# A change to a kernel

A Trainium2 kernel in raw Bass. Each change is traced through the code before it is run; then its result is given, and at the end why.

## The inputs

From the reference program:

~~~python
D_MODEL = 1024
BATCH = 1
SEQ = 512
DEPTH = 1
CHUNK = 64
EPS = 1e-6
ROPE_THETA = 10000.0
N_BRANCH = 3
D_BRANCH = 1024
MLSTM_HEADS = 4
MLSTM_HD = 256
D_MLSTM = MLSTM_HEADS * MLSTM_HD
CONV_W = 4
MLSTM_F_BIAS = 3.0
DSA_HEADS = 8
DSA_HD = 128
D_DSA = DSA_HEADS * DSA_HD
IDX_HEADS = 8
IDX_HD = 64
DSA_TOPK = 256
Q_BLOCK = 128
N_MEM = 256
MEM_HEADS = 4
MEM_HD = 256
D_MEM = MEM_HEADS * MEM_HD
SPLITS = (2 * D_MLSTM, D_MLSTM, 2 * MLSTM_HEADS, D_MLSTM, D_MLSTM,
          D_DSA, D_DSA, D_DSA, D_DSA, IDX_HEADS * IDX_HD, IDX_HD, IDX_HEADS,
          D_MEM, D_MEM, N_BRANCH * D_MODEL)
D_IN = (2 * D_MLSTM + D_MLSTM + 2 * MLSTM_HEADS + D_MLSTM + D_MLSTM
        + 4 * D_DSA + IDX_HEADS * IDX_HD + IDX_HD + IDX_HEADS
        + 2 * D_MEM + N_BRANCH * D_MODEL)
kernel_name = 'hybrid_mlstm_dsa_memxattn_block'
_drawn_inputs = setup_inputs
def setup_inputs(seed: int = 0) -> dict:
    key = jax.random.key(seed)
    ks = jax.random.split(key, 18)
    f32 = jnp.float32
    nrm = lambda k, shape, scale: jax.random.normal(k, shape, f32) * scale
    gain = lambda k, shape: 1.0 + 0.02 * jax.random.normal(k, shape, f32)
    x = jax.random.normal(ks[0], (BATCH, SEQ, D_MODEL), f32)
    mem = jax.random.normal(ks[1], (BATCH, N_MEM, D_MODEL), f32)
    offsets = jax.random.randint(ks[2], (BATCH, 1), 0, 1024, dtype=jnp.int32)
    positions = offsets + jnp.arange(SEQ, dtype=jnp.int32)[None, :]
    gate_off = jnp.array([0.0, MLSTM_F_BIAS], f32)[None, :, None]
    return {
        'x': x,
        'mem': mem,
        'positions': positions,
        'norm_g': gain(ks[3], (DEPTH, D_MODEL)),
        'mem_norm_g': gain(ks[4], (DEPTH, D_MODEL)),
        'w_in': nrm(ks[5], (DEPTH, D_MODEL, D_IN), D_MODEL ** -0.5),
        'conv_w': nrm(ks[6], (DEPTH, CONV_W, 2 * D_MLSTM), CONV_W ** -0.5),
        'conv_b': nrm(ks[7], (DEPTH, 2 * D_MLSTM), 0.01),
        'mlstm_gate_b': gate_off + nrm(ks[8], (DEPTH, 2, MLSTM_HEADS), 0.1),
        'mlstm_norm_g': gain(ks[9], (DEPTH, MLSTM_HEADS, MLSTM_HD)),
        'dsa_q_norm_g': gain(ks[10], (DEPTH, DSA_HD)),
        'dsa_k_norm_g': gain(ks[11], (DEPTH, DSA_HD)),
        'mem_q_norm_g': gain(ks[12], (DEPTH, MEM_HD)),
        'mem_k_norm_g': gain(ks[13], (DEPTH, MEM_HD)),
        'w_mem_kv': nrm(ks[14], (DEPTH, D_MODEL, 2 * D_MEM), D_MODEL ** -0.5),
        'w_branch': nrm(ks[15], (DEPTH, N_BRANCH, D_BRANCH, D_MODEL), D_BRANCH ** -0.5),
        'w_out': nrm(ks[16], (DEPTH, D_MODEL, D_MODEL), D_MODEL ** -0.5),
    }
def setup_inputs(seed=0):
    import zlib
    import numpy as np
    out = dict(_drawn_inputs(seed))
    spreads = {}
    factors = {'norm_g': 6.448,
     'mem_norm_g': 8.0,
     'conv_b': 8.0,
     'mlstm_norm_g': 8.0,
     'dsa_q_norm_g': 8.0,
     'dsa_k_norm_g': 8.0,
     'mem_q_norm_g': 8.0,
     'mem_k_norm_g': 8.0}
    for name, (base, spread) in spreads.items():
        noise = np.random.default_rng([zlib.crc32(name.encode()), seed]).standard_normal(out[name].shape)
        drawn = base * np.exp(spread * noise) if base else spread * noise
        out[name] = __import__('jax').numpy.asarray(drawn.astype(out[name].dtype))
    for name, factor in factors.items():
        out[name] = (out[name] * factor).astype(out[name].dtype)
    return out
~~~

## The kernel

This version passes the check below. Parts that the changes do not touch are left out, as marked.

~~~python
from contextlib import ExitStack
import numpy as np
import concourse.bass as bass
from concourse import mybir
F32 = mybir.dt.float32
F32R = mybir.dt.float32r
I32 = mybir.dt.int32
ALU = mybir.AluOpType
ACT = mybir.ActivationFunctionType
AX = mybir.AxisListType.X
P = 128
S = 512
# ... lines 13 to 15 left out
KH = KT // 2
# ... lines 17 to 26 left out
A_HEADS, A_HD = 4, 256
# ... lines 28 to 37 left out
OPERANDS, PRODUCTS = 11, 7
# ... lines 39 to 43 left out
C_OA = C_IF + 2 * A_HEADS
# ... lines 45 to 50 left out
I_COLS = I_HD + I_HEADS + 2 * A_HEADS
# ... lines 52 to 66 left out
class Panels:
    def __init__(self):
        self.panel, self.loads, self.uses = 0, 0, [0, 0, 0, 0]
    def take(self, panels, loads, banks):
# ... lines 71 to 73 left out
        self.uses = [u + b for u, b in zip(self.uses, banks)]
# ... lines 75 to 85 left out
AS = _plan.take(0, 0, (A_HEADS,) * 4)
GA = _plan.take(4, 8, (4,) * 4)
# ... lines 88 to 106 left out
def hybrid_block(nc, x, mem, positions, norm_g, mem_norm_g, w_in, conv_w, conv_b, mlstm_gate_b,
# ... lines 108 to 110 left out
    with ctx:
        def sb(name, shape, dt=F32):
            return ctx.enter_context(nc.sbuf_tensor(name, shape, dt))
        def sem(name):
            return ctx.enter_context(nc.semaphore(name))
        hT_hi = sb("hT_hi", [P, KT, S], F32R)
        hT_lo = sb("hT_lo", [P, KT, S], F32R)
        w_raw = sb("w_raw", [P, 2, KH, S])
        w_hi = sb("w_hi", [P, 2, KH, S], F32R)
        w_hi_at = nc.sbuf_base - 4 * 2 * KH * S
        w_lo = sb("w_lo", [P, 2, KH, S], F32R)
# ... lines 122 to 128 left out
        pick = sb("pick", [A_HEADS, A_HEADS, P])
# ... lines 130 to 143 left out
        maxrow = sig[0:A_HEADS, 1, :]
# ... lines 145 to 180 left out
        rows = merged[0:A_HEADS, 0:2048].rearrange("p (r n) -> p r n", r=4)
# ... lines 182 to 222 left out
        w_flat = [w[:, :, :, :].rearrange("p h k n -> p h (k n)") for w in (w_raw, w_hi, w_lo)]
# ... lines 224 to 230 left out
        u_first = merged[:, 3072:3840].rearrange("p (t n) -> p t n", t=2)
        u_second = w_lo_f32[:, :].rearrange("p (t n) -> p t n", t=2)[:, :, 1536:1920]
        u_fifth = yF[:, 3072:3840].rearrange("p (t n) -> p t n", t=2)
# ... lines 234 to 242 left out
        gcols = small[:, 108:140].rearrange("p (k h t) -> p k h t", k=2, h=A_HEADS)
# ... lines 244 to 246 left out
        gate_b = small[0:A_HEADS, 188:190]
# ... lines 248 to 253 left out
        banks = [ctx.enter_context(nc.psum_tensor(f"proj{b}", [P, S], F32)) for b in range(4)]
# ... lines 255 to 263 left out
        w_landed, idx2_landed = [sem("w_landed0"), sem("w_landed1")], sem("idx2_landed")
        w_hi_done, w_lo_done, w_used = sem("w_hi_done"), sem("w_lo_done"), sem("w_used")
# ... lines 266 to 293 left out
        a_vhigh, a_qkhigh, a_qklow, a_athigh, a_atlow = (sem("a_vhigh"), sem("a_qkhigh"), sem("a_qklow"),
                                                         sem("a_athigh"), sem("a_atlow"))
        a_vlow, a_half = sem("a_vlow"), sem("a_half")
        raw_landed = {slot: sem(f"raw_{slot}_landed") for slot in "abcdef"}
        op_high, op_low, op_used, u_done = sem("op_high"), sem("op_low"), sem("op_used"), sem("u_done")
        t_done, u_saved, u_added, u_read = sem("t_done"), sem("u_saved"), sem("u_added"), sem("u_read")
# ... lines 300 to 333 left out
        def _(sp):
            def load(p, parts):
                for kh in range(2):
                    sp.wait_ge(w_lo_done, p * 2 + (kh - 1))
                    at = 0
                    for w, c0, n in parts:
                        sp.dma_start(w_raw[:, kh, :, at:at + n], w_cols(w, kh * KH, c0, n)).then_inc(w_landed[kh], 16)
                        at += n
            def load_half(p, w, c0, kh):
                sp.wait_ge(w_lo_done, p * 2 + kh - 1)
                sp.dma_start(w_raw[:, kh], w_cols(w, kh * KH, c0, 512)).then_inc(w_landed[kh], 16)
# ... lines 345 to 351 left out
            def load_piece(j, c0):
                kh, k0, k1 = PIECES[j]
                sp.dma_start(w_raw[:, kh, k0:k1, :], wkv[(kh * KH + k0) * P:(kh * KH + k1) * P, c0:c0 + 512]
                             .rearrange("(k p) n -> p k n", p=P))\
                    .then_inc(w_landed[kh] if j in LAST_PIECES else piece_landed[j], 16)
# ... lines 357 to 366 left out
            sp.wait_ge(w_lo_done, 1)
# ... lines 368 to 410 left out
            def load_head(h, first, last):
                left = [(h * A_HD + C_OA, A_HD), (h * A_HD + C_ZA, P)]
                right = [(h * A_HD + (C_ZA + P), P), (h * A_HD + C_VA, A_HD)]
                sp.wait_ge(op_low, h * OPERANDS + 1)
                raw_half(raw_e, "e", h * A_HD + C_KA, 0)
                if first:
                    sp.wait_ge(proj_done[3], GB[2][3] + 4)
                sp.wait_ge(op_low, h * OPERANDS + 2)
                raw_half(raw_f, "f", h * A_HD + C_KA, 1)
                raw_block(raw_a, "a", left, 0)
                raw_block(raw_b, "b", right, 0)
                if first:
                    sp.wait_ge(g_merged, 8)
                    sp.dma_start(merged_kept, merged[:, :]).then_inc(kept, 16)
                    sp.wait_ge(kept, 16)
                raw_block(raw_c, "c", left, 1)
                raw_block(raw_d, "d", right, 1)
                if not last:
                    sp.wait_ge(op_low, h * OPERANDS + 3)
                    raw_half(raw_e, "e", h * A_HD + (C_QA + A_HD), 0)
                    sp.wait_ge(op_low, h * OPERANDS + 4)
                    raw_half(raw_f, "f", h * A_HD + (C_QA + A_HD), 1)
            sp.wait_ge(w_lo_done, 2 * (GB[0] + 4))
            load_queries(0, True)
            load_head(0, True, False)
            with sp.Fori(1, A_HEADS - 1) as h:
                load_head(h, False, False)
            load_head(A_HEADS - 1, False, True)
            last = (A_HEADS - 1) * OPERANDS
            sp.wait_ge(t_done, 4 * A_HEADS)
            sp.wait_ge(op_low, last + 8)
            load_half_of = [(wi, C_GATE, 256), (wb[0], 0, 256)]
            for kh in range(2):
                if kh:
                    sp.wait_ge(op_low, last + 10)
                for i, (w, c0, n) in enumerate(load_half_of):
                    sp.dma_start(w_raw[:, kh, :, i * 256:(i + 1) * 256], w_cols(w, kh * KH, c0, n)).then_inc(w_landed[kh], 16)
            sp.wait_ge(op_low, last + OPERANDS)
            sp.wait_ge(u_done, 2 * PRODUCTS * A_HEADS)
            sp.wait_ge(u_added, 6 * A_HEADS)
            sp.dma_start(merged[:, :], merged_kept).then_inc(kept_back, 16)
            with sp.Fori(1, 4) as j:
                load(j + GA[0], [(wi, j * 256 + C_GATE, 256), (wb[0], j * 256, 256)])
            sp.wait_ge(ys_lo, 3 * KT)
            for t in range(TT):
                sp.dma_start(x_in[:, t], x[0, t * P:(t + 1) * P, :]).then_inc(x_again, 16)
            with sp.Fori(0, 2) as c:
                load(c + OUT[0], [(wo, c * 512, 512)])
            for c in range(2):
                for t in range(TT):
                    sp.wait_ge(bank_empty[t], OUT[2][t] + c + 1)
                    sp.dma_start(out[0, t * P:(t + 1) * P, c * 512:(c + 1) * 512],
                                 x_in[:, t, c * 512:(c + 1) * 512]).then_inc(out_sent, 16)
            sp.wait_ge(out_sent, 16 * 2 * TT)
        @block.tensor
        def _(pe):
            mm, turn = nc.tensor.matmul, nc.tensor.transpose
            def products(ps, lhs, rhs, k0, first, last, before_k=None, mid=()):
                for k in range(KH):
                    if k == KH // 2:
                        for hook in mid:
                            hook()
                    if before_k is not None:
                        for before in before_k[k]:
                            pe.wait_ge(*before)
                    for j, (a, b) in enumerate(((0, 0), (0, 1), (1, 0))):
                        ins = mm(ps, lhs[a](k, k0), rhs[b](k, k0), start=(first and k == 0 and j == 0),
                                 stop=(last and k == KH - 1 and j == 2))
                return ins
            def panel(p, blocks, hooks=None):
                hooks = hooks or {}
                slot = 0
                for kh in range(2):
                    pe.wait_ge(w_lo_done, p * 2 + (kh + 1))
                    for n, (b, used, lhs, rhs, width, before) in enumerate(blocks):
                        for hook in hooks.get(slot, ()):
                            hook()
                        slot += 1
# ... lines 489 to 492 left out
                        ins = products(banks[b][:, 0:width], lhs(kh), rhs(kh), kh * KH, kh == 0, kh == 1,
# ... lines 494 to 498 left out
            def w_as_lhs(c0):
                return lambda kh: [lambda k, k0, w=w: w[:, kh, k, c0:c0 + P] for w in (w_hi, w_lo)]
            def w_as_rhs(n):
                return lambda kh: [lambda k, k0, w=w: w[:, kh, k, 0:n] for w in (w_hi, w_lo)]
# ... lines 503 to 539 left out
            def gates_to_rows():
                pe.wait_ge(gate_steps, 1)
                pe.wait_ge(xT_lo, 12)
                for kind in range(2):
                    for t in range(TT):
                        ins = turn(att[kind][0:A_HEADS, t * P:(t + 1) * P],
                                   ifr[:, t, kind * A_HEADS:(kind + 1) * A_HEADS], ident[:, :])
# ... lines 547 to 582 left out
            def kv_panel(i, hooks, by_piece=(None, None)):
                p = KV_PANEL[i]
                for kh in range(2):
                    if by_piece[kh] is None:
                        pe.wait_ge(w_lo_done, 2 * p + kh + 1)
                    for m in range(MT):
# ... lines 589 to 594 left out
                        ins = products(banks[b][:, :], tokens(memT, m)(kh), w_as_rhs(512)(kh), kh * KH, kh == 0, kh == 1,
# ... lines 596 to 609 left out
            def first_products(m, k0, k1, waits):
                for k in range(k0, k1):
                    for wait in waits.get(k, ()):
                        pe.wait_ge(*wait)
                    for j, (a, b) in enumerate(((0, 0), (0, 1), (1, 0))):
                        ins = mm(banks[m][:, :], memT[a][:, k, m * P:(m + 1) * P], (w_hi, w_lo)[b][:, k // KH, k % KH, :],
# ... lines 616 to 621 left out
            first_products(0, 2, 4, {2: [(w_first_lo, 3), (xT_lo, 1)], 3: [(w_lo_done, 1)]})
            turn_tile(3)
            first_products(1, 2, 4, {2: [(xT_lo, 2)]}).then_inc(w_used, 1)
            first_products(0, 4, 8, {4: [(w_first_lo, 4), (xT_lo, 3)], 6: [(w_lo_done, 2)]}).then_inc(proj_done[0], 1)
            first_products(1, 4, 8, {4: [(xT_lo, 4)]}).then_inc(proj_done[1], 1)
            kv_panel(1, {}, ([[(w_first_lo, 5)], [], [(w_lo_done, 3)], []], None))
# ... lines 628 to 632 left out
            for kh in range(2):
                pe.wait_ge(xT_lo, 11 + kh)
                ins = products(banks[NARROW_BANK][0:I_COLS, :],
# ... lines 636 to 641 left out
            for t in range(1, TT):
                b = IDX_BANKS[t]
                for kh in range(2):
                    pe.wait_ge(w_lo_done, 2 * IDX_PANEL + kh + 1)
# ... lines 646 to 649 left out
                    ins = products(banks[b][:, :], tokens(hT, t)(kh), w_as_rhs(512)(kh), kh * KH, kh == 0, kh == 1,
# ... lines 651 to 659 left out
            def gates_to_columns():
                pe.wait_ge(gate_steps, 6)
                pe.wait_ge(km_ready, 1)
                for kind in range(2):
                    for t in range(TT):
                        c = (kind * TT + t) * A_HEADS
                        ins = turn(att[0][:, c:c + A_HEADS], rows[:, kind, t * P:(t + 1) * P],
                                   ident[0:A_HEADS, 0:A_HEADS])
# ... lines 668 to 720 left out
            def m_body(h, first, last):
# ... lines 722 to 760 left out
            def b_body(h, first, last):
# ... lines 762 to 793 left out
            a_st_bank = (att[1][:, 0:S], banks[0][:, 0:S - P], banks[1][:, 0:2 * P], banks[1][:, 2 * P:3 * P])
# ... lines 795 to 805 left out
            def a_numerators(h):
                pe.wait_ge(a_atlow, h * 4 + 4)
                pe.wait_ge(a_vlow, h * 2 + 2)
# ... lines 809 to 823 left out
            def queries_keys(h, first):
                for c in range(2):
                    for kh in range(2):
# ... lines 827 to 829 left out
                        for e in range(2):
# ... lines 831 to 838 left out
                            for k in range(KH):
                                for j, (a, b_) in enumerate(((0, 0), (0, 1), (1, 0))):
                                    ins = mm(banks[b][:, :], w[a][:, k, e * P:(e + 1) * P], hT[b_][:, kh * KH + k, :],
# ... lines 842 to 854 left out
            first_pair, second_pair, last_pair = (banks[0], banks[1]), (banks[2], banks[3]), (att[2], att[3])
            def unit_product(h, i, lhs, to, start, before):
# ... lines 857 to 859 left out
                for t in range(2):
# ... lines 861 to 866 left out
                    ins.then_inc(u_done, 1)
# ... lines 868 to 879 left out
            def a_body(h, first, last):
                queries_keys(h, first)
                unit(h, first)
            turns_of(pe, None, A_HEADS, 0, a_body)
            g = A_HEADS - 1
            pe.wait_ge(a_atd, 4 * A_HEADS)
            pe.wait_ge(u_added, 6 * A_HEADS)
            gated(GA, 0, (0, 1, 2, 3), y_split(3), {1: [lambda: a_numerators(g)], 4: [lambda: a_turn_h(g)]})
            with pe.Fori(1, 4) as j:
                gated(GA, j, (2, 3, 0, 1), None)
# ... lines 890 to 893 left out
        def _(act):
            A_ = nc.scalar.activation
            steps = Steps(act, act_step)
            def split_hi(p, kh, loads, n, before=None):
                act.wait_ge(w_landed[kh], loads * 16)
# ... lines 899 to 902 left out
                A_(w_hi[:, kh, :, 0:n], w_raw[:, kh, :, 0:n], ACT.Copy).then_inc(w_hi_done, 1)
            def split_y(src, tiles=range(KT)):
                for k in tiles:
                    A_(y_hi[:, k, :], src[:, k * S:(k + 1) * S], ACT.Copy).then_inc(ys_hi, 1)
# ... lines 907 to 916 left out
            def mem_high(n):
# ... lines 918 to 924 left out
                for k in range(4):
# ... lines 926 to 929 left out
                    ins = A_(memT_hi[:, kk, i * P:(i + 1) * P], turn_bank(n, k)[:, k * P:(k + 1) * P], ACT.Copy,
                             scale=memg_col[:, kk:kk + 1])
                ins.then_inc(mem_hi, 1)
            def high(n):
# ... lines 934 to 936 left out
                A_(hT_hi[:, half * 4:half * 4 + 4, c * P:(c + 1) * P],
                   att[TURN_BANK[n]][:, :].rearrange("p (k n) -> p k n", k=4), ACT.Copy).then_inc(xT_hi, 1)
            def piece_high(j):
                kh, k0, k1 = PIECES[j]
                if j in LAST_PIECES:
                    act.wait_ge(w_landed[kh], LAST_PIECES[j])
# ... lines 943 to 946 left out
                A_(w_hi[:, kh, k0:k1, :], w_raw[:, kh, k0:k1, :], ACT.Copy)\
                    .then_inc(w_hi_done if j in LAST_PIECES else w_first_hi, 1)
# ... lines 949 to 955 left out
            def kv_evac(i, m):
# ... lines 957 to 960 left out
                if i < 2:
                    A_(km_raw[:, m * D + i * 512:m * D + (i + 1) * 512], banks[b][:, :], ACT.Copy, scale=xrs[:, m:m + 1])\
                        .then_inc(bank_empty[b], 1)
                else:
                    if i == 2 and m == 0:
                        act.wait_ge(x_turned, 12)
                    A_(vm[:, m, (i - 2) * 512:(i - 1) * 512], banks[b][:, :], ACT.Copy, scale=xrs[:, m:m + 1])\
# ... lines 968 to 970 left out
            A_(scratch[:, 0:1], memg_rows[0:1, 0:1], ACT.Copy)
# ... lines 972 to 1005 left out
            A_(idx2_hi, idx2_raw, ACT.Copy).then_inc(idx2_hi_done, 1)
# ... lines 1007 to 1015 left out
            A_(kiF, banks[NARROW_BANK][0:I_COLS, :], ACT.Copy).then_inc(bank_empty[NARROW_BANK], 1)
            def q_highs(t):
                act.wait_ge(qi_rotated, t + 1)
                A_(q_pair[t][:, :, 0].bitcast(F32R), qi_rot[:, t].rearrange("p (h n) -> p h n", h=I_HEADS), ACT.Copy)\
                    .then_inc(q_high, 1)
            def idx_copy(f):
                n = (2, 3, 4, 5, 6, 7, 0, 1)[f]
                act.wait_ge(idx_turned, n + 1)
                A_(idxT[f], att[(3, 0, 3, 3, 3, 3, 1, 2)[f]][:, :], ACT.Copy).then_inc(idx_copied, 1)
            def gate_copies():
                act.wait_ge(ki_turned, 1)
                k4 = att[3][:, 0:TT * I_COLS].rearrange("p (t n) -> p t n", t=TT)
                A_(wi8, k4[:, :, I_HD:I_HD + I_HEADS], ACT.Copy, scale=float(np.float32(I_HEADS ** -0.5)))
                A_(ifr, k4[:, :, I_HD + I_HEADS:I_COLS], ACT.Copy).then_inc(gate_steps, 1)
            def k_highs():
                act.wait_ge(ki_rotated, 1)
                for d in range(2):
                    ins = A_(k_pair[:, :, 0, d].bitcast(F32R), ki_rot, ACT.Copy)
# ... lines 1034 to 1080 left out
            def m_probs_high(h):
                for g in range(2):
                    act.wait_ge(m_pturned, h * 2 + (g + 1))
                    A_(m_pT[0][:, :, g * 2 * P:(g + 1) * 2 * P],
                       att[3 - 3 * g][:, :].rearrange("p (m n) -> p m n", m=MT), ACT.Copy).then_inc(m_phigh, 1)
            def m_evac(h, first):
                for e in range(2):
# ... lines 1088 to 1091 left out
                    A_(m_qh[:, e, :], banks[e][:, :], ACT.Copy, scale=gqk[:, e:e + 1])
                    A_(m_qfull[:, e, :], banks[e][:, :], ACT.Copy, scale=gqk[:, e:e + 1])
                    ins = A_(m_sq[:, e, :], banks[e][:, :], ACT.Square)
                    ins.then_inc(bank_empty[e], 1)
                for e in range(2):
# ... lines 1097 to 1100 left out
                    A_(m_zs[:, e, :], banks[b][:, :], ACT.Silu).then_inc(bank_empty[b], 1)
            def m_body(h, first, last):
                p = h + MS[0]
                split_hi(p, 1, h * 2 + (MS[1] + 2), 512, (3, h + MS[2][3]))
                if first:
                    for g in range(M_HEADS):
                        act.wait_ge(km_turned, g + 1)
                        A_(km_hi[:, g * 512:(g + 1) * 512], att[g][:, :], ACT.Copy)
                    act.wait_ge(km_turned, M_HEADS)
                    for g in range(M_HEADS):
                        A_(km_full[:, g * 512:(g + 1) * 512], att[g][:, :], ACT.Copy).then_inc(km_ready, 1)
                else:
                    m_exps(h - 1)
                if last:
# ... lines 1115 to 1117 left out
                if last:
# ... lines 1119 to 1132 left out
            def b_raw_copies(h, first):
                for t in range(TT):
# ... lines 1135 to 1140 left out
                    A_(b_raw[:, t, :], banks[t][:, 0:384], ACT.Copy).then_inc(bank_empty[t], 1)
# ... lines 1142 to 1147 left out
            def b_values_high(h):
                act.wait_ge(bank_empty[3], h + (BS[2][3] + 1))
                A_(b_vh, b_raw[:, :, 2 * P:3 * P], ACT.Copy).then_inc(b_vhigh, 1)
            def b_probs_high(h):
                ph = b_pT[0][:, :].rearrange("p (b n) -> p b n", n=P)
                for t in range(TT):
                    act.wait_ge(b_pturned, h * 4 + (t + 1))
                    A_(ph[:, t:4 * t + 1:3, :],
                       att[(t + 2) % 4][:, 0:(t + 1) * P].rearrange("p (s n) -> p s n", n=P), ACT.Copy)\
                        .then_inc(b_phigh, 1)
            def b_body(h, first, last):
# ... lines 1159 to 1174 left out
                if last:
# ... lines 1176 to 1181 left out
                A_(b_zs, banks[0][:, :], ACT.Silu).then_inc(bank_empty[0], 1)
# ... lines 1183 to 1185 left out
                A_(sig[:, 0], banks[1][:, :], ACT.Sigmoid).then_inc(bank_empty[1], 1)
                act.wait_ge(b_turned, h * 2 + 1)
                A_(b_qT[0][:, :], att[0][:, :], ACT.Copy).then_inc(b_qhigh, 1)
                act.wait_ge(b_turned, h * 2 + 2)
                A_(b_kT[0][:, :], att[1][:, :], ACT.Copy).then_inc(b_khigh, 1)
            turns_of(act, steps, B_HEADS, 0, b_body)
            def gates(sec, j, n, to):
                for b in range(2):
# ... lines 1194 to 1196 left out
                    A_(to[b], banks[b][:, :], ACT.Sigmoid).then_inc(bank_empty[b], 1)
# ... lines 1198 to 1224 left out
            def operand_high(n, h, first=False):
                if n < 4:
                    act.wait_ge(raw_landed["ef"[n % 2]], h * 64 + 32 * (n // 2 + 1))
                elif n in (4, 5, 8):
                    act.wait_ge(raw_landed["acxxd"[n - 4]], h * 32 + 32)
                else:
                    act.wait_ge(t_done, h * 4 + {6: 1, 7: 2, 9: 3, 10: 4}[n])
                if n == 0:
                    act.wait_ge(*((w_used, GB[0] + 4) if first else (u_done, h * 14 - 2)))
                elif n == 1:
                    act.wait_ge(*((proj_done[3], GB[2][3] + 4) if first else (u_done, h * 14)))
                elif n == 2:
                    act.wait_ge(*((b_y, B_HEADS) if first else (u_done, h * 14 - 4)))
                elif n in (3, 5):
                    act.wait_ge(op_used, h * 2 + (1 if n == 3 else 2))
                elif n == 4:
                    act.wait_ge(proj_done[1], h + (AS[2][1] + 1))
                elif n == 6:
                    act.wait_ge(proj_done[3], h + (AS[2][3] + 1))
                else:
                    act.wait_ge(u_done, h * 14 + 2 * (n - 6))
                A_(operand(op_hi, n), raw_of(n, first), ACT.Copy).then_inc(op_high, 1)
            operand_high(0, 0, True)
            gates(GB, 3, 3, gb_sig)
            def second_half_gates(h):
                for t in range(2):
                    act.wait_ge(u_done, h * 14 + (t + 13))
                    A_(a_oz[:, 2 + t, 0:P], last_half[t][:, A_HD:UNIT_N], ACT.Silu)
                act.wait_ge(a_ozd, h * 2 + 1)
                for t in range(2):
                    A_(a_o[:, t], last_half[t][:, 0:A_HD], ACT.Sigmoid).then_inc(u_read, 1)
            last_half = (att[2], att[3])
# ... lines 1257 to 1262 left out
            def a_finish(h):
                for e in range(2):
                    act.wait_ge(a_turned, h * 2 + (e + 1))
                    A_(yF[:, bass.ds(h * (2 * S) + e * S, S)], att[e][:, :], ACT.Copy, scale=hg[:, e:e + 1]).then_inc(a_y, 1)
# ... lines 1267 to 1270 left out
            def a_weights(h):
                act.wait_ge(a_md_done, h + 1)
                for s in range(TT):
                    ins = A_(a_w[:, st_off(s):st_off(s) + P], a_md[:, s, :], ACT.Exp, bias=hcol[:, 0, s:s + 1])
                    if s < TT - 1:
                        A_(a_w[:, st_off(s) + P:st_off(s + 1)], att[0][:, (s + 1) * P:S], ACT.Exp,
                           bias=hcol[:, 0, s:s + 1])
                ins.then_inc(a_wdone, 1)
            def a_weights_high(h):
                for s in range(TT):
                    act.wait_ge(a_atd, h * 4 + (s + 1))
                    at = slice(st_off(s), st_off(s + 1))
                    A_(a_ath[:, at], a_w[:, at], ACT.Copy).then_inc(a_athigh, 1)
            def unit_save(h, i, src, dst, nth):
                for t in range(2):
                    act.wait_ge(u_done, h * 14 + (2 * i + t + 1))
                    A_(dst[:, t], src[t][:, 0:UNIT_N], ACT.Copy).then_inc(u_saved, 1)
            def a_body(h, first, last):
                operand_high(1, h, first)
                if first:
                    act.wait_ge(s_made, 1)
                    act.wait_ge(proj_done[2], GB[2][2] + 4)
                    for f in range(4):
                        A_(s_parts[0][:, f], s_full[f], ACT.Copy).then_inc(s_high, 1)
                else:
                    second_half_gates(h - 1)
                    act.wait_ge(u_read, h * 2)
                    A_(scratch[:, 1:2], a_o[0:1, 0, 0:1], ACT.Copy).then_inc(a_half, 1)
                operand_high(2, h, first)
                operand_high(3, h, first)
                if not first:
                    a_norm(h - 1)
                operand_high(4, h, first)
                silu_of(0, h)
                silu_of(1, h)
                operand_high(5, h, first)
# ... lines 1307 to 1314 stand in the diff
                else:
                    act.wait_ge(a_turned, h * 2)
                for b in range(4):
# ... lines 1318 to 1349 stand in the diff
            act.wait_ge(u_done, 2 * PRODUCTS * A_HEADS)
            second_half_gates(g)
            act.wait_ge(u_read, 2 * A_HEADS)
            A_(scratch[:, 1:2], a_o[0:1, 0, 0:1], ACT.Copy).then_inc(a_half, 1)
            act.wait_ge(w_landed[1], (GA[1] + 2) * 16)
            A_(w_hi[:, 1], w_raw[:, 1], ACT.Copy).then_inc(w_hi_done, 1)
            split_y(yF, range(0, 4))
            a_norm(g)
            split_y(yF, range(4, 6))
            a_finish(g)
            act.wait_ge(a_y, 2 * A_HEADS)
            split_y(yF, range(6, KT))
            split_hi(GA[0] + 1, 0, GA[1] + 4, 512)
            ga_sig = [sig[:, 0], sig[:, 1]]
            gates(GA, 0, 4, ga_sig)
            def split_merged():
                act.wait_ge(g_merged, 14)
                act.wait_ge(proj_done[3], OUT[2][3])
                split_y(merged, range(KT - 2))
            with act.Fori(1, 3) as j:
                gb_body(GA, j, j + 4, j * 2 + (GA[1] + 4), ga_sig)
                gates(GA, j, j + 4, ga_sig)
            gb_body(GA, 3, 7, OUT[1] + 1, ga_sig)
            split_merged()
            gates(GA, 3, 7, ga_sig)
            act.wait_ge(g_merged, 16)
            split_y(merged, range(KT - 2, KT))
            split_hi(OUT[0], 1, OUT[1] + 1, 512, (1, OUT[2][1]))
            split_hi(OUT[0] + 1, 0, OUT[1] + 2, 512)
            split_hi(OUT[0] + 1, 1, OUT[1] + 2, 512, (3, OUT[2][3] + 1))
        @block.vector
        def _(dve):
            V = nc.vector
            steps = Steps(dve, dve_step)
            then = steps.then
            def split_lo(p, kh, n):
                dve.wait_ge(w_hi_done, p * 2 + (kh + 1))
                V.tensor_tensor(w_lo[:, kh, :, 0:n], w_raw[:, kh, :, 0:n], w_hi[:, kh, :, 0:n].bitcast(F32),
                                ALU.subtract).then_inc(w_lo_done, 1)
            def split_y(src, times, tiles=range(KT)):
                for k in tiles:
                    dve.wait_ge(ys_hi, (times - 1) * KT + k + 1)
                    V.tensor_tensor(y_lo[:, k, :], src[:, k * S:(k + 1) * S], y_hi[:, k, :].bitcast(F32),
                                    ALU.subtract).then_inc(ys_lo, 1)
# ... lines 1394 to 1406 left out
            def mem_low(n):
# ... lines 1408 to 1412 left out
                for k in range(4):
# ... lines 1414 to 1417 left out
                    ins = V.scalar_tensor_tensor(memT_lo[:, kk, i * P:(i + 1) * P],
                                                 turn_bank(n, k)[:, k * P:(k + 1) * P],
                                                 memg_col[:, kk:kk + 1],
                                                 memT_hi[:, kk, i * P:(i + 1) * P].bitcast(F32), ALU.mult, ALU.subtract)
                ins.then_inc(xT_lo, 1)
            def low(n):
# ... lines 1424 to 1427 left out
                V.tensor_tensor(hT_lo[at], att[TURN_BANK[n]][:, :].rearrange("p (k n) -> p k n", k=4),
                                hT_hi[at].bitcast(F32), ALU.subtract).then_inc(xT_lo, 1)
            def piece_low(j):
                kh, k0, k1 = PIECES[j]
                if j in LAST_PIECES:
                    dve.wait_ge(w_hi_done, 1 + sorted(LAST_PIECES).index(j))
                elif j:
                    dve.wait_ge(w_first_hi, pieces_to(j) - 1)
                V.tensor_tensor(w_lo[:, kh, k0:k1, :], w_raw[:, kh, k0:k1, :], w_hi[:, kh, k0:k1, :].bitcast(F32),
                                ALU.subtract).then_inc(w_lo_done if j in LAST_PIECES else w_first_lo, 1)
# ... lines 1438 to 1441 left out
            then(V.tensor_copy(w_hi[:, 0, 0:1, :], w_raw[:, 0, 0:1, :]))
# ... lines 1443 to 1487 left out
            V.tensor_tensor(idx2_lo, idx2_raw, idx2_hi.bitcast(F32), ALU.subtract).then_inc(idx2_lo_done, 1)
# ... lines 1489 to 1515 left out
            def join(a, b, heads):
                a4 = a.rearrange("p (h two d) -> p h two d", h=heads, two=2)
                b4 = b.rearrange("p (h two d) -> p h two d", h=heads, two=2)
                V.tensor_tensor(a4[:, :, 0], a4[:, :, 0], b4[:, :, 1], ALU.subtract)
                return V.tensor_tensor(a4[:, :, 1], a4[:, :, 1], b4[:, :, 0], ALU.add)
            def rotate_queries(t):
# ... lines 1522 to 1525 left out
                ins = rotate(a, qi_b, banks[b][:, :], cos32[:, t], sin32[:, t], I_HEADS)
# ... lines 1527 to 1529 left out
            def q_lows(t):
                dve.wait_ge(q_high, t + 1)
                V.tensor_tensor(q_pair[t][:, :, 1], qi_rot[:, t].rearrange("p (h n) -> p h n", h=I_HEADS),
                                q_pair[t][:, :, 0], ALU.subtract).then_inc(q_low, 1)
            def rotate_keys():
# ... lines 1535 to 1541 left out
                V.tensor_tensor(a[:, :, 0:h], a[:, :, 0:h], b[:, :, h:], ALU.subtract)
                V.tensor_tensor(a[:, :, h:], a[:, :, h:], b[:, :, 0:h], ALU.add).then_inc(ki_rotated, 1)
            def k_lows():
                dve.wait_ge(k_high, 1)
                for d in range(2):
                    ins = V.tensor_tensor(k_pair[:, :, 1, d], ki_rot, k_pair[:, :, 0, d], ALU.subtract)
                ins.then_inc(k_low, 1)
            def gate_in():
                dve.wait_ge(gate_steps, 2)
                dve.wait_ge(small_landed, 16 * 3)
                then(V.tensor_scalar(rows[:, 0], att[0][0:A_HEADS, :], gate_b[:, 0:1], None, ALU.add))
                V.tensor_scalar(rows[:, 1], att[1][0:A_HEADS, :], gate_b[:, 1:2], None, ALU.add).then_inc(gate_steps, 1)
                dve.wait_ge(gate_steps, 3)
                V.scalar_tensor_tensor(rows[:, 2], rows[:, 1], -1.0, rows[:, 1], ALU.mult, ALU.max).then_inc(gate_steps, 1)
            def gate_scans():
                dve.wait_ge(gate_steps, 5)
                then(V.scalar_tensor_tensor(rows[:, 1], rows[:, 1], 0.0, rows[:, 3], ALU.min, ALU.subtract))
                then(V.memset(rows[:, 2], 1.0))
                then(V.tensor_tensor_scan(rows[:, 3], rows[:, 2], rows[:, 1], 0.0, ALU.mult, ALU.add))
                then(V.tensor_tensor(rows[:, 0], rows[:, 0], rows[:, 3], ALU.subtract))
# ... lines 1562 to 1620 left out
            def m_probs(h):
                for g in range(2):
                    dve.wait_ge(m_phigh, h * 2 + (g + 1))
                    ph, pl = [p[:, :, g * 2 * P:(g + 1) * 2 * P] for p in m_pT]
                    V.tensor_tensor(pl, att[3 - 3 * g][:, :].rearrange("p (m n) -> p m n", m=MT), ph.bitcast(F32),
                                    ALU.subtract).then_inc(m_pcopied, 1)
# ... lines 1627 to 1632 left out
            def m_body(h, first, last):
# ... lines 1634 to 1639 left out
                tile = 1 if first else 2 if last else 3
# ... lines 1641 to 1646 left out
                split_lo(p + 1, 0, 384 if last else 512)
# ... lines 1648 to 1652 left out
                else:
                    dve.wait_ge(gate_steps, 7)
                    V.tensor_copy(gcols, att[0][:, 0:2 * TT * A_HEADS]
                                  .rearrange("p (k t h) -> p k h t", k=2, t=TT)).then_inc(gate_steps, 1)
                    dve.wait_ge(tabs_ready, 8)
                for r in range(6 if first else 5 if last else 3):
                    top_round(tile)
                if last:
# ... lines 1661 to 1683 left out
            def b_probs(h):
                for t in range(TT):
# ... lines 1686 to 1688 left out
                    V.tensor_tensor(pl, att[(t + 2) % 4][:, 0:(t + 1) * P].rearrange("p (s n) -> p s n", n=P),
                                    ph.bitcast(F32), ALU.subtract).then_inc(b_pcopied, 1)
# ... lines 1691 to 1709 left out
            def b_body(h, first, last):
# ... lines 1711 to 1736 left out
                split_lo(p + 2, 0, 512 if last else 384)
                dve.wait_ge(b_qhigh, h + 1)
                V.tensor_tensor(b_qT[1][:, :], att[0][:, :], b_qT[0][:, :].bitcast(F32), ALU.subtract).then_inc(b_qcopied, 1)
                dve.wait_ge(b_khigh, h + 1)
                V.tensor_tensor(b_kT[1][:, :], att[1][:, :], b_kT[0][:, :].bitcast(F32), ALU.subtract).then_inc(b_kcopied, 1)
                dve.wait_ge(b_vhigh, h + 1)
                V.tensor_tensor(b_vl, b_raw[:, :, 2 * P:3 * P], b_vh.bitcast(F32), ALU.subtract).then_inc(b_vlow, 1)
# ... lines 1744 to 1747 left out
                V.tensor_tensor(merged[:, bass.ds(h * S, S)], banks[2][:, :], sig[:, 0], ALU.mult)\
# ... lines 1749 to 1753 left out
            def gb_merge(sec, j, n, to):
                for b in range(2):
                    dve.wait_ge(bank_empty[b], j + (sec[2][b] + 1))
                    dve.wait_ge(proj_done[2 + b], j + (sec[2][2 + b] + 1))
                    V.tensor_tensor(to[b], banks[2 + b][:, :], to[b], ALU.mult).then_inc(bank_empty[2 + b], 1)
# ... lines 1759 to 1786 left out
            def operand_low(n, h, first=False):
                dve.wait_ge(op_high, h * OPERANDS + (n + 1))
                V.tensor_tensor(operand(op_lo, n), raw_of(n, first), operand(op_hi, n).bitcast(F32), ALU.subtract)\
                    .then_inc(op_low, 1)
            operand_low(0, 0, True)
            gb_merge(GB, 3, 3, gb_sig)
            def a_conv_of(b, h):
# ... lines 1794 to 1796 left out
                u, acc = banks[b], a_conv[:, b % 2, :]
# ... lines 1798 to 1808 left out
            def a_load_params(h, first):
                if not first:
                    dve.wait_ge(a_y, h * 2)
                V.tensor_copy(hcol, gcols.rearrange("p k h t -> p k (h t)")[:, :, bass.ds(h * TT, TT)])
                V.tensor_copy(pick[:, 0, :], pick.rearrange("p h n -> p (h n)")[:, bass.ds(h * P, P)])
                V.tensor_copy(hg, cols[:, bass.ds(h * 2 + 80, 2)]).then_inc(a_params, 1)
# ... lines 1815 to 1824 left out
            def a_variance(h):
                dve.wait_ge(a_norm_steps, h * 5 + 2)
                V.tensor_scalar(a_ss, a_ss, 1.0 / A_HD, EPS, ALU.mult, ALU.add).then_inc(a_norm_steps, 1)
            def a_gated(h):
                dve.wait_ge(a_norm_steps, h * 5 + 4)
                V.tensor_tensor(a_s, a_ri, a_den, ALU.mult).then_inc(a_norm_steps, 1)
                dve.wait_ge(a_norm_steps, h * 5 + 5)
                dve.wait_ge(a_ozd, h * 2 + 2)
                for t in range(TT):
                    V.scalar_tensor_tensor(a_hn[:, t, :], att[t][:, 0:A_HD], a_s[:, t:t + 1], a_oz[:, t, :],
                                           ALU.mult, ALU.mult).then_inc(a_hnd, 1)
            def a_spread_mask(h):
                dve.wait_ge(a_spread, h + 1)
                dve.wait_ge(a_qk, h * 4 + 3)
                V.tensor_tensor(a_md, att[0][:, :].rearrange("p (t n) -> p t n", t=TT),
                                causal[:, :].unsqueeze(1).to_broadcast([P, TT, P]), ALU.add).then_inc(a_md_done, 1)
            def unit_add(h, i, src, buf, nth):
                dve.wait_ge(u_saved, h * 6 + nth)
                for t in range(2):
                    dve.wait_ge(u_done, h * 14 + (2 * i + t + 1))
                    V.tensor_tensor(buf[:, t], src[t][:, 0:UNIT_N], buf[:, t], ALU.add).then_inc(u_added, 1)
            def values_low(h, half, src):
                dve.wait_ge(a_vhigh, h * 2 + (half + 1))
                V.tensor_tensor(a_vl[:, 2 * half:2 * half + 2], src[:, :, P:UNIT_N],
                                a_vh[:, 2 * half:2 * half + 2, 0:A_HD].bitcast(F32), ALU.subtract).then_inc(a_vlow, 1)
            def a_body(h, first, last):
                a_conv_params(h)
                operand_low(1, h, first)
                if first:
                    for f in range(4):
                        dve.wait_ge(s_high, f + 1)
                        V.tensor_tensor(s_parts[1][:, f], s_full[f], s_parts[0][:, f].bitcast(F32), ALU.subtract)\
                            .then_inc(s_low, 1)
                    dve.wait_ge(gate_steps, 9)
                    dve.wait_ge(s_low, 4)
                    V.tensor_copy(a_vh[:, :, A_HD:A_HD + 2], ones[:, :].unsqueeze(1).to_broadcast([P, TT, 2])).then_inc(ones_set, 1)
                operand_low(2, h, first)
# ... lines 1862 to 1881 stand in the diff
                for b in range(4):
                    src = (a_qT if b < 2 else a_kT)[:, b % 2, :]
                    hi = a_qh[:, b * S:(b + 1) * S] if b < 2 else a_kh[b - 2][:, :]
                    V.tensor_tensor((a_ql if b < 2 else a_kl)[:, b % 2 * S:(b % 2 + 1) * S], src, hi.bitcast(F32),
                                    ALU.subtract).then_inc(a_qklow, 1)
# ... lines 1887 to 1906 stand in the diff
                    V.tensor_tensor(a_atl[:, at], a_w[:, at], a_ath[:, at].bitcast(F32), ALU.subtract).then_inc(a_atlow, 1)
            turns_of(dve, steps, A_HEADS, A_PER, a_body)
            g = A_HEADS - 1
            split_lo(GA[0], 1, 512)
            split_y(yF, 3, range(0, 4))
            a_denominators(g)
            a_variance(g)
            a_gated(g)
            split_y(yF, 3, range(4, KT))
            split_lo(GA[0] + 1, 0, 512)
            dve.wait_ge(kept_back, 16)
            ga_sig = [sig[:, 0], sig[:, 1]]
            gb_merge(GA, 0, 4, ga_sig)
            with dve.Fori(1, 3) as j:
                gb_body(GA, j, j + 4, ga_sig)
            gb_body(GA, 3, 7, ga_sig, lambda: split_y(merged, 4, range(KT - 2)))
            split_y(merged, 4, range(KT - 2, KT))
            split_lo(OUT[0], 1, 512)
            split_lo(OUT[0] + 1, 0, 512)
            dve.wait_ge(x_again, 16 * TT)
            for c in range(2):
                for t in range(TT):
                    dve.wait_ge(proj_done[t], OUT[2][t] + c + 1)
                    o = x_in[:, t, c * 512:(c + 1) * 512]
                    V.tensor_tensor(o, banks[t][:, :], o, ALU.add).then_inc(bank_empty[t], 1)
                if c == 0:
                    split_lo(OUT[0] + 1, 1, 512)
        @block.gpsimd
        def _(pool):
            G = nc.gpsimd
            steps = Steps(pool, pool_step)
            steps.then(G.memset(ident[:, :], 0.0))
            G.affine_select(out=ident[:, :], in_=ident[:, :], compare_op=ALU.not_equal, fill=1.0, base=0,
                            pattern=[[-1, P]], channel_multiplier=1).then_inc(ident_set, 1)
            G.memset(causal[:, :], 0.0)
# ... lines 1942 to 1944 left out
            G.affine_select(out=pick[:, :, :], in_=pick[:, :, :], compare_op=ALU.not_equal, fill=-1.0, base=0,
                            pattern=[[-1, A_HEADS], [0, P]], channel_multiplier=1).then_inc(consts, 1)
# ... lines 1947 to 1962 left out
            G.tensor_tensor(km_lo, km_full, km_hi[:, :].bitcast(F32), ALU.subtract).then_inc(km_low, 1)
            with pool.Fori(0, M_HEADS) as h:
                pool.wait_ge(bank_empty[1], h + (MS[2][1] + 1))
                G.tensor_tensor(m_sq[:, 0, :], m_sq[:, 0, :], m_sq[:, 1, :], ALU.add).then_inc(m_added, 1)
                G.tensor_tensor(m_ql, m_qfull, m_qh.bitcast(F32), ALU.subtract).then_inc(m_qlow, 1)
# ... lines 1968 to 1973 left out
                G.tensor_tensor(m_v[1], m_vfull, m_v[0].bitcast(F32), ALU.subtract).then_inc(m_vcopied, 1)
# ... lines 1975 to 1991 left out
            steps.then(G.tensor_tensor(s_full[0], s_full[2], s_full[0], ALU.subtract))
            steps.then(G.tensor_tensor(s_full[2], s_full[1], s_full[2], ALU.subtract))
            G.tensor_tensor(s_full[3], s_full[3], s_full[2], ALU.subtract).then_inc(s_made, 1)
            def a_gate(h, half):
                pool.wait_ge(a_half, h * 2 + (half + 1))
                oz = a_oz[:, 2 * half:2 * half + 2]
                G.tensor_tensor(oz, a_o, oz, ALU.mult).then_inc(a_ozd, 1)
            def weight_sums(h):
                pool.wait_ge(raw_landed["b"], h * 32 + 32)
                pool.wait_ge(op_low, h * OPERANDS + 5)
                G.tensor_tensor(raw_a, raw_b, raw_a, ALU.subtract).then_inc(t_done, 1)
                pool.wait_ge(raw_landed["d"], h * 32 + 32)
                pool.wait_ge(op_low, h * OPERANDS + 7)
                G.tensor_tensor(raw_a, raw_d, raw_a, ALU.subtract).then_inc(t_done, 1)
                G.tensor_tensor(raw_b, raw_d, raw_b, ALU.subtract).then_inc(t_done, 1)
                pool.wait_ge(t_done, h * 4 + 2)
                G.tensor_tensor(raw_c, raw_c, raw_a, ALU.subtract).then_inc(t_done, 1)
            weight_sums(0)
            a_gate(0, 0)
            with pool.Fori(1, A_HEADS) as h:
# ... lines 2012 to 2015 left out
            a_gate(A_HEADS - 1, 1)
            a_powers(A_HEADS - 1)
# ... lines 2018 to 2021 left out
def kernel(**inputs):
# ... lines 2023 to 2032 left out
    narrow = np.concatenate([w[:, C_KI:C_KI + I_HD + I_HEADS], w[:, C_IF:C_IF + 2 * A_HEADS]], axis=1)
# ... lines 2034 to 2040 left out
~~~

## The check

Each version is built for the chip and then run in the instruction-level simulator with its race detector on. The run must end, and the outputs must be finite and agree with the reference within bounds. A version can fail by a data race, a semaphore race, a deadlock, NaN or inf, wrong values, a read of memory that it has not written, or a refusal by the build. The simulator fills memory that was never written with NaN and refuses most reads of bytes that still belong to an earlier tile.

## Change 1, to the kernel above

~~~diff
--- before.py
+++ after.py
@@ -1307,8 +1307,12 @@
                 if not first:
                     a_finish(h - 1)
                 operand_high(6, h, first)
+                unit_save(h, 0, last_half, u_first, 0)
+                operand_high(7, h)
                 silu_of(2, h)
                 silu_of(3, h)
+                operand_high(8, h)
+                unit_save(h, 2, (banks[2], banks[3]), u_fifth, 1)
                 act.wait_ge(a_qk, h * 4 + 4)
                 if first:
                     act.wait_ge(s_low, 4)
@@ -1318,32 +1322,28 @@
                     src = (a_qT if b < 2 else a_kT)[:, b % 2, :]
                     dst = a_qh[:, b * S:(b + 1) * S] if b < 2 else a_kh[b - 2][:, :]
                     A_(dst, src, ACT.Copy).then_inc(a_qkhigh, 1)
-                unit_save(h, 0, last_half, u_first, 0)
-                operand_high(7, h)
-                operand_high(8, h)
+                operand_high(9, h)
+                unit_save(h, 3, last_half, u_second, 2)
                 a_weights(h)
-                unit_save(h, 2, (banks[2], banks[3]), u_fifth, 1)
-                operand_high(9, h)
+                operand_high(10, h)
                 act.wait_ge(u_added, h * 6 + 2)
                 if not first:
                     act.wait_ge(a_ozd, h * 2)
                     act.wait_ge(a_hnd, h * 4)
                 A_(a_o, u_first[:, :, 0:A_HD], ACT.Sigmoid)
                 A_(a_oz[:, 0:2, 0:P], u_first[:, :, A_HD:UNIT_N], ACT.Silu)
-                unit_save(h, 3, last_half, u_second, 2)
-                operand_high(10, h)
+                if last:
+                    act.wait_ge(w_landed[0], (GA[1] + 2) * 16)
+                    act.wait_ge(u_done, h * 14 + 12)
+                    A_(w_hi[:, 0], w_raw[:, 0], ACT.Copy).then_inc(w_hi_done, 1)
+                else:
+                    operand_high(0, h + 1)
                 for half, src in ((0, u_second), (1, u_fifth)):
                     act.wait_ge(u_added, h * 6 + (4 + 2 * half))
                     A_(a_vh[:, 2 * half:2 * half + 2, 0:A_HD], src[:, :, P:UNIT_N], ACT.Copy).then_inc(a_vhigh, 1)
                     ins = A_(a_oz[:, 2 * half:2 * half + 2, P:A_HD], src[:, :, 0:P], ACT.Silu)
                     if half == 0:
                         ins.then_inc(a_half, 1)
-                if last:
-                    act.wait_ge(w_landed[0], (GA[1] + 2) * 16)
-                    act.wait_ge(u_done, h * 14 + 12)
-                    A_(w_hi[:, 0], w_raw[:, 0], ACT.Copy).then_inc(w_hi_done, 1)
-                else:
-                    operand_high(0, h + 1)
                 a_weights_high(h)
             turns_of(act, steps, A_HEADS, 0, a_body)
             g = A_HEADS - 1
@@ -1862,20 +1862,19 @@
                 operand_low(3, h, first)
                 if not first:
                     a_denominators(h - 1)
+                    a_variance(h - 1)
                 a_conv_of(0, h)
                 if not first:
-                    a_variance(h - 1)
+                    a_gated(h - 1)
                 a_conv_of(1, h)
-                if not first:
-                    a_gated(h - 1)
                 operand_low(4, h, first)
                 operand_low(5, h, first)
+                a_load_params(h, first)
                 operand_low(6, h, first)
                 a_conv_of(2, h)
                 a_conv_of(3, h)
-                a_load_params(h, first)
+                operand_low(7, h)
                 a_spread_mask(h)
-                operand_low(7, h)
                 operand_low(8, h)
                 unit_add(h, 1, (banks[0], banks[1]), u_first, 2)
                 dve.wait_ge(a_qkhigh, h * 4 + 4)
@@ -1887,20 +1886,20 @@
                 operand_low(9, h)
                 unit_add(h, 4, (banks[2], banks[3]), u_second, 6)
                 operand_low(10, h)
-                values_low(h, 0, u_second)
                 unit_add(h, 5, (att[2], att[3]), u_fifth, 4)
-                values_low(h, 1, u_fifth)
-                if last:
-                    dve.wait_ge(w_hi_done, 2 * GA[0] + 1)
-                    V.tensor_tensor(w_lo[:, 0], w_raw[:, 0], w_hi[:, 0].bitcast(F32), ALU.subtract).then_inc(w_lo_done, 1)
-                else:
-                    operand_low(0, h + 1)
                 dve.wait_ge(a_wdone, h + 1)
                 for s in range(TT):
                     dve.wait_ge(a_st, h * 4 + (1, 2, 4, 4)[s])
                     at = slice(st_off(s), st_off(s + 1))
                     src = (att[1][:, 0:S], banks[0][:, 0:S - P], banks[1][:, 0:2 * P], banks[1][:, 2 * P:3 * P])[s]
                     V.scalar_tensor_tensor(a_w[:, at], src, A_HD ** -0.5, a_w[:, at], ALU.mult, ALU.mult).then_inc(a_atd, 1)
+                if last:
+                    dve.wait_ge(w_hi_done, 2 * GA[0] + 1)
+                    V.tensor_tensor(w_lo[:, 0], w_raw[:, 0], w_hi[:, 0].bitcast(F32), ALU.subtract).then_inc(w_lo_done, 1)
+                else:
+                    operand_low(0, h + 1)
+                values_low(h, 0, u_second)
+                values_low(h, 1, u_fifth)
                 for s in range(TT):
                     dve.wait_ge(a_athigh, h * 4 + (s + 1))
                     at = slice(st_off(s), st_off(s + 1))
~~~

### Trace

1. The hunks, in order.
   - ACT, lines 1307 on: `unit_save(h, 0, ...)` (att[2], att[3] into `u_first`) and `operand_high(7)` move before `silu_of(2)`. `operand_high(8)` and `unit_save(h, 2, ...)` (banks[2], banks[3] into `u_fifth`) move before the `a_qk` wait.
   - ACT, lines 1318 on: `operand_high(9)` and `unit_save(h, 3, ...)` (`u_second`) move before `a_weights`, and `operand_high(10)` moves up. The `if last` copy into `w_hi[:, 0]`, or `operand_high(0, h + 1)`, moves before the `a_vh` copies that read `u_second` and `u_fifth`.
   - DVE, lines 1862 on: `a_variance`, `a_gated`, `a_load_params` and `operand_low(7)` move earlier.
   - DVE, lines 1887 on: the `a_w` products (`a_atd`) move up. The `if last` write of `w_lo[:, 0]`, or `operand_low(0, h + 1)`, now precedes both `values_low` calls.

2. Do the `u_saved` and `u_added` counts still name the same events? ACT saves 0, 2, 3 in that order, giving 2, 4, 6 at h = 0, 8, 10, 12 at h = 1 and 20, 22, 24 at h = 3. DVE adds 1, 4, 5, waiting for `u_saved` 2, 6, 4 plus 6h. Both orders are unchanged, so the counts stand.

3. Can ACT stall on the earlier save 0 and operand 7? Both need `u_done` h*14+2, product 0. `operand_high(6)` and `operand_low(6)` precede them, and DVE goes on to convs 2 and 3 without needing silu 2 or 3 by any printed line. `a_spread_mask` needs `a_qk` h*4+3; it now follows `operand_low(7)`, whose high part is issued before `silu_of(2)`. No cycle appears in those lines.

4. Save 2 now needs `u_done` h*14+6 before `a_qkhigh` is produced. A cycle would need TensorE to put the scores before product 2. The body of `unit` is left out, so that order is not settled here.

5. DVE's earlier calls: `a_load_params(h)` waits `a_y` 2h, which `a_finish(h-1)` gives before `operand_high(6)`; `operand_low(5)` sits ahead of it on DVE. The wait is inside the function and travels with it, so `hg` is not overwritten under `a_finish`. `a_gated(h-1)` carries its waits on `a_norm_steps` and `a_ozd`, fed by ACT work that comes before `silu_of(0)`.

6. Which bytes is `u_second`? `w_lo_f32[:, :].rearrange("p (t n) -> p t n", t=2)[:, :, 1536:1920]`. `w_lo` is `[P, 2, KH, S]`. Since the name points to a float32 alias on the bytes of `w_lo`, whose definition line is left out, each half is 4*512 = 2048 columns and t is the half. So `u_second[:, 0]` is columns 1536 to 1919 of `w_lo[:, 0]`, inside its k = 3 row of 512.

7. For h = 0, 1, 2 the moved call is `operand_low(0, h + 1)`. The operand views are left out; the slice starting at 1536 suggests they end there (4*384 = 1536), but this is not shown.

8. For h = 3 the moved line is `V.tensor_tensor(w_lo[:, 0], w_raw[:, 0], w_hi[:, 0].bitcast(F32), ALU.subtract)`, covering all 2048 columns, hence `u_second[:, 0]`. In the old order `values_low(h, 0, u_second)` came first on DVE and waited `a_vhigh` 7, so both ACT's and DVE's reads of `u_second` for `a_vh` and `a_vl` were over. Now neither precedes the write.

9. Does any other wait hold the write back from ACT's reads? The write waits `w_hi_done` 2*GA[0]+1. ACT raises that in `A_(w_hi[:, 0], w_raw[:, 0], ACT.Copy).then_inc(w_hi_done, 1)`, now ahead of `A_(a_vh[...], src[:, :, P:UNIT_N])` and `A_(a_oz[..., P:A_HD], src[:, :, 0:P])`. DVE's earlier waits, `a_wdone` 4 and `a_st` up to 16, follow `a_weights` and TensorE's scores, neither of which follows these reads. ACT's reads wait only `u_added` 22, long since given. As the Trainium skill's overview says, engines run in parallel and order only through semaphores. So ACT's reads and DVE's overwrite are released by the same copy, with nothing between them.

10. The values are also lost. `values_low(3, 0, u_second)` follows the overwrite on DVE, so for t = 0 it subtracts `a_vh` from low parts of the `C_GATE` and `wb[0]` weights. So the values of `u_second[:, 0]` that head 3's `a_vl` needs are gone, whatever the race does. `u_second[:, 1]` lies in `w_lo[:, 1]`, which is written later by `split_lo(GA[0], 1, 512)`; `u_fifth` lies in `yF`. Those are untouched by this write.

11. Ranking: the unordered pair on `w_lo[:, 0]` columns 1536 to 1919, ACT reading against DVE writing at the last head, is met during the run. The lost values would show only later, after that write. A hang from step 4 is only possible. The forecast is a data race, with the lost values behind it.

Verdict before the run: it fails with a data race (chance of passing: 4 in 100).

### Result

The version failed with a data race.

~~~text
RaceCondition: Single-core race (core 0)
WRITE(w_lo) without proper synchronization with prior op READ(w_lo_f32_71) which is Activation instruction #579, but this WRITE is only synchronized with Activation instructions through #578.
Prior Instruction I-5229 : ACT Activation wait:S[u_added]>=22 out=[dt.float32r@a_vh_61_set:[[1032, 128], [258, 2], [1, 256]]] in=[dt.float32@w_lo_f32_71_set+1664:[[4096, 128], [2048, 2], [1, 256]], 0, 1, 0] func=ActivationFunctionType.Copy  update:S[a_vhigh]++1
Current Instruction I-6879 : DVE TensorTensor wait:S[w_hi_done]>=59 out=[dt.float32r@w_lo_set:[[4096, 128], [1, 2048]]] in=[dt.float32@w_raw_set:[[4096, 128], [1, 2048]], dt.float32@w_hi_set:[[4096, 128], [1, 2048]]] op=AluOpType.subtract  update:S[w_lo_done]++1
~~~

## Trying a fix

Steps 9 and 10 found it: I-5229 is the `a_vh` read, I-6879 the `w_lo[:, 0]` write released by `w_hi_done` 59. That write belongs behind both `values_low`. Likewise, moved save 3 and operand 10 no longer hold `kept_back`'s DMA behind ACT's `u_first` reads; `a_half` 7 must.

~~~diff
--- before.py
+++ after.py
@@ -449,4 +449,5 @@
             sp.wait_ge(u_done, 2 * PRODUCTS * A_HEADS)
             sp.wait_ge(u_added, 6 * A_HEADS)
+            sp.wait_ge(a_half, 2 * A_HEADS - 1)
             sp.dma_start(merged[:, :], merged_kept).then_inc(kept_back, 16)
             with sp.Fori(1, 4) as j:
@@ -1894,11 +1895,11 @@
                     src = (att[1][:, 0:S], banks[0][:, 0:S - P], banks[1][:, 0:2 * P], banks[1][:, 2 * P:3 * P])[s]
                     V.scalar_tensor_tensor(a_w[:, at], src, A_HD ** -0.5, a_w[:, at], ALU.mult, ALU.mult).then_inc(a_atd, 1)
+                if not last:
+                    operand_low(0, h + 1)
+                values_low(h, 0, u_second)
+                values_low(h, 1, u_fifth)
                 if last:
                     dve.wait_ge(w_hi_done, 2 * GA[0] + 1)
                     V.tensor_tensor(w_lo[:, 0], w_raw[:, 0], w_hi[:, 0].bitcast(F32), ALU.subtract).then_inc(w_lo_done, 1)
-                else:
-                    operand_low(0, h + 1)
-                values_low(h, 0, u_second)
-                values_low(h, 1, u_fifth)
                 for s in range(TT):
                     dve.wait_ge(a_athigh, h * 4 + (s + 1))
~~~

`values_low(3, 1, u_fifth)` waits `a_vhigh` 8, which ACT raises after both of its `u_second` reads, so the `w_lo[:, 0]` write follows every reader. `a_half` 7 comes after the `u_first` reads; ACT reaches it on loads that SP has already issued, so no printed cycle arises. The eighth `a_half` increment is a later one of ACT's. Hidden aliases of `w_hi` and the left-out tail remain the risk; a pass is likely. Chance of passing: 80 in 100.

The patched version failed with a data race.

~~~text
RaceCondition: Single-core race (core 0)
WRITE(w_lo) without proper synchronization with prior op READ(w_lo_f32_71) which is DVE instruction #925, but this WRITE is only synchronized with DVE instructions through #920.
Prior Instruction I-6880 : DVE TensorTensor wait:S[a_vhigh]>=7 out=[dt.float32r@a_vl_62_set:[[1024, 128], [1, 512]]] in=[dt.float32@w_lo_f32_71_set+1664:[[4096, 128], [2048, 2], [1, 256]], dt.float32@a_vh_61_set:[[1032, 128], [258, 2], [1, 256]]] op=AluOpType.subtract  update:S[a_vlow]++1
Current Instruction I-6884 : DVE TensorTensor wait:S[w_hi_done]>=59 out=[dt.float32r@w_lo_set:[[4096, 128], [1, 2048]]] in=[dt.float32@w_raw_set:[[4096, 128], [1, 2048]], dt.float32@w_hi_set:[[4096, 128], [1, 2048]]] op=AluOpType.subtract  update:S[w_lo_done]++1
~~~

### A second try, on top of the first

The run shows that the race with ACT no longer stops it, but that the first patch fell short on DVE itself. I-6880 is `values_low(3, 0, u_second)`, DVE #925; I-6884 is the `w_lo[:, 0]` write, covered only through #920. Program order between two DVE instructions is not completion. `w_hi_done` 59 cannot cover #925, because ACT now raises it without waiting for `a_vlow` or for any other increment that DVE makes behind #925. In the kernel above, ACT copied `w_hi[:, 0]` only after `u_added` 24, from `unit_add` 5, which followed `values_low(h, 0, ...)`; change 1 moved both. The repair needs a completion wait before the write. `a_vlow` counts two per head, so 2 * A_HEADS = 8 covers both reads, and serves the later `w_lo[:, 1]` write as well.

~~~diff
--- before.py
+++ after.py
@@ -1900,4 +1900,5 @@
                 values_low(h, 1, u_fifth)
                 if last:
+                    dve.wait_ge(a_vlow, 2 * A_HEADS)
                     dve.wait_ge(w_hi_done, 2 * GA[0] + 1)
                     V.tensor_tensor(w_lo[:, 0], w_raw[:, 0], w_hi[:, 0].bitcast(F32), ALU.subtract).then_inc(w_lo_done, 1)
~~~

At the last head `a_vlow` reaches 8 exactly when both `values_low` calls have finished, and both precede the wait on DVE, so it ends and the overwrite comes after the reads. Nothing those calls need depends on `w_lo_done` of this write. The wait adds no increment, so every count stands. A later conflict in the left-out lines, hidden so far, is the remaining risk; passing is likelier than not. Chance of passing: 82 in 100.

The patched version passed the check.

The run bears out the order of the `w_lo[:, 0]` write behind ACT's reads and DVE's own at the last head (the patched version was not run on a chip). The patch cures the `w_lo[:, 0]` faults, giving up the early write there; `operand_low(0, h + 1)` stays early. For this write alone `a_vlow` 7 would be enough: it completes DVE's `u_second` read, while `values_low(h, 1, u_fifth)` reads `yF` and its wait for `a_vhigh` 8 still holds the write behind ACT's reads. No run tested SP's `a_half` wait alone, so its race is unproven.

## Why change 1 failed

Engines are ordered only by semaphores, as the Trainium skill's architecture page says, and the message shows the write ordered only through ACT's #578, one short of the read, #579. Before the change, `w_hi_done` was raised after ACT's reads of `u_second`, and `values_low` stood ahead of the write.

The second run adds the rule for one engine: being earlier in DVE's program is not having finished. The Trainium skill's VectorE page measures stale reads between two DVE operations with no semaphore; here the checker demands the same of a write after a read. The `a_vlow` wait answers the checker: no run here shows wrong values without it.

The SP wait is for a likely race not seen in a run: `operand_high(10)` and save 3 now precede ACT's reads of `u_first`, so no printed wait of SP's holds the DMA into `merged` behind them.

A chip would be harmed by the failing version: even in DVE order, `values_low` reads overwritten columns.

The trace in hindsight. Steps 6 and 9 decided it: the aliased columns, and `w_hi_done` now raised before ACT's reads. Step 10's lost values follow from the printed DVE order; the patched version lacks that fault, since its write follows `values_low`.

Step 8 is wrong on one point: that `values_low` came first on DVE did not make its read "over". The wait for `u_added` 24 before ACT's copy did that, and the second run shows the write unprotected without it.

Step 1 noted that `operand_high(10)` moved, but no later step followed it to `sp.wait_ge(op_low, last + OPERANDS)` and the DMA into `merged`, so the likely race on `u_first` was missed.

Steps 4 and 7 rested on left-out lines. The patched version keeps the ACT order of step 4 and the early `operand_low(0, h + 1)` of step 7 and passes, which settles both doubts in the simulator.

To carry over. When a producer's copy and semaphore increment move ahead of reads on the same engine, look for every waiter on that count, or on a count raised behind it, that overwrites what those reads use, including aliased views, DMAs in other queues, and a writer whose own earlier reads were known complete only through that count.
